# Low-part key tiles in the differential-attention score products, and the SBUF slots of the q/k and last conv-group value tiles

A Trainium2 kernel in Tile, reviewed for correctness before it was run.

## The reference

~~~python
import math
import jax, jax.numpy as jnp
from jax import lax
import numpy as np
D_MODEL = 2048
BATCH = 1
SEQ = 512
DEPTH = 1
CONV_WIDTH = D_MODEL // 2
ATTN_WIDTH = D_MODEL - CONV_WIDTH
DIFF_HEAD_DIM = 64
V_HEAD_DIM = 2 * DIFF_HEAD_DIM
N_DIFF_HEADS = ATTN_WIDTH // V_HEAD_DIM
CONV_KERNEL = 31
D_FF = -(-8 * D_MODEL // (3 * 256)) * 256
IN_WIDTH = 2 * CONV_WIDTH + 3 * ATTN_WIDTH
Q_BLOCK = 128
EPS = 1e-6
LN_EPS = 1e-5
kernel_name = "hymba_conformer_conv_diff_attn_swiglu"
def rmsnorm(x, g):
    xf = x.astype(jnp.float32)
    y = xf * lax.rsqrt(jnp.mean(xf * xf, axis=-1, keepdims=True) + EPS)
    return (y * g.astype(jnp.float32)).astype(x.dtype)
def conformer_conv(u, w_dw, b_dw, ln_g, ln_b):
    a, gate = jnp.split(u, 2, axis=-1)
    h = a * jax.nn.sigmoid(gate)
    h = jnp.pad(h, ((0, 0), (CONV_KERNEL - 1, 0), (0, 0)))
    h = lax.conv_general_dilated(
        h, w_dw[:, None, :], window_strides=(1,), padding='VALID',
        dimension_numbers=('NWC', 'WIO', 'NWC'),
        feature_group_count=CONV_WIDTH) + b_dw
    hf = h.astype(jnp.float32)
    mu = jnp.mean(hf, axis=-1, keepdims=True)
    var = jnp.mean(jnp.square(hf - mu), axis=-1, keepdims=True)
    hf = (hf - mu) * lax.rsqrt(var + LN_EPS) * ln_g.astype(jnp.float32) + ln_b.astype(jnp.float32)
    return jax.nn.silu(hf).astype(u.dtype)
def diff_attention(q, k, v, lam):
    seq = q.shape[1]
    scale = DIFF_HEAD_DIM ** -0.5
    outs = []
    for i in range(seq // Q_BLOCK):
        q0 = i * Q_BLOCK
        kend = q0 + Q_BLOCK
        qb = q[:, q0:kend]
        kb = k[:, :kend]
        vb = v[:, :kend]
        s = jnp.einsum('bqhcd,bkhcd->bhcqk', qb, kb).astype(jnp.float32) * scale
        qpos = q0 + jnp.arange(Q_BLOCK)[:, None]
        kpos = jnp.arange(kend)[None, :]
        s = jnp.where(kpos <= qpos, s, -jnp.inf)
        p = jax.nn.softmax(s, axis=-1)
        a = p[:, :, 0] - lam * p[:, :, 1]
        outs.append(jnp.einsum('bhqk,bkhd->bqhd', a.astype(v.dtype), vb))
    return jnp.concatenate(outs, axis=1)
def setup_inputs(seed: int = 0) -> dict:
    key = jax.random.key(seed)
    ks = jax.random.split(key, 20)
    f32 = jnp.float32
    nrm = lambda k, shape, s: jax.random.normal(k, shape, f32) * s
    return {
        "x": nrm(ks[0], (BATCH, SEQ, D_MODEL), 1.0),
        "norm1_g": 1.0 + nrm(ks[1], (DEPTH, D_MODEL), 0.02),
        "w_in": nrm(ks[2], (DEPTH, D_MODEL, IN_WIDTH), D_MODEL ** -0.5),
        "conv_w": nrm(ks[3], (DEPTH, CONV_KERNEL, CONV_WIDTH), CONV_KERNEL ** -0.5),
        "conv_b": nrm(ks[4], (DEPTH, CONV_WIDTH), 0.02),
        "conv_ln_g": 1.0 + nrm(ks[5], (DEPTH, CONV_WIDTH), 0.02),
        "conv_ln_b": nrm(ks[6], (DEPTH, CONV_WIDTH), 0.02),
        "lam_q1": nrm(ks[7], (DEPTH, DIFF_HEAD_DIM), 0.1),
        "lam_k1": nrm(ks[8], (DEPTH, DIFF_HEAD_DIM), 0.1),
        "lam_q2": nrm(ks[9], (DEPTH, DIFF_HEAD_DIM), 0.1),
        "lam_k2": nrm(ks[10], (DEPTH, DIFF_HEAD_DIM), 0.1),
        "subln_g": 1.0 + nrm(ks[11], (DEPTH, V_HEAD_DIM), 0.02),
        "w_out": nrm(ks[12], (DEPTH, D_MODEL, D_MODEL), D_MODEL ** -0.5),
        "norm2_g": 1.0 + nrm(ks[13], (DEPTH, D_MODEL), 0.02),
        "w_gate": nrm(ks[14], (DEPTH, D_MODEL, D_FF), D_MODEL ** -0.5),
        "w_up": nrm(ks[15], (DEPTH, D_MODEL, D_FF), D_MODEL ** -0.5),
        "w_down": nrm(ks[16], (DEPTH, D_FF, D_MODEL), D_FF ** -0.5),
        "final_g": 1.0 + nrm(ks[17], (D_MODEL,), 0.02),
    }
def reference(x, norm1_g, w_in, conv_w, conv_b, conv_ln_g, conv_ln_b,
              lam_q1, lam_k1, lam_q2, lam_k2, subln_g, w_out, norm2_g,
              w_gate, w_up, w_down, final_g):
    B, S, _ = x.shape
    c2 = 2 * CONV_WIDTH
    for l in range(DEPTH):
        lam_init = 0.8 - 0.6 * math.exp(-0.3 * l)
        h = rmsnorm(x, norm1_g[l])
        z = h @ w_in[l]
        u_conv = z[..., :c2]
        q = z[..., c2:c2 + ATTN_WIDTH].reshape(B, S, N_DIFF_HEADS, 2, DIFF_HEAD_DIM)
        k = z[..., c2 + ATTN_WIDTH:c2 + 2 * ATTN_WIDTH].reshape(B, S, N_DIFF_HEADS, 2, DIFF_HEAD_DIM)
        v = z[..., c2 + 2 * ATTN_WIDTH:].reshape(B, S, N_DIFF_HEADS, V_HEAD_DIM)
        conv_out = conformer_conv(u_conv, conv_w[l], conv_b[l], conv_ln_g[l], conv_ln_b[l])
        lam = (jnp.exp(jnp.sum(lam_q1[l].astype(jnp.float32) * lam_k1[l].astype(jnp.float32)))
               - jnp.exp(jnp.sum(lam_q2[l].astype(jnp.float32) * lam_k2[l].astype(jnp.float32)))
               + lam_init)
        o = diff_attention(q, k, v, lam)
        o = rmsnorm(o, subln_g[l]) * (1.0 - lam_init)
        attn_out = o.reshape(B, S, ATTN_WIDTH)
        mix = jnp.concatenate([conv_out, attn_out], axis=-1) @ w_out[l]
        x = x + mix
        h = rmsnorm(x, norm2_g[l])
        x = x + (jax.nn.silu(h @ w_gate[l]) * (h @ w_up[l])) @ w_down[l]
    return rmsnorm(x, final_g)
_first_inputs = setup_inputs
def setup_inputs(seed=0):
    import zlib
    import numpy as np
    out = dict(_first_inputs(seed))
    spreads = {}
    factors = {'norm1_g': 2.815,
     'conv_b': 3.78,
     'conv_ln_g': 5.96,
     'conv_ln_b': 6.963,
     'lam_k1': 3.034,
     'lam_q2': 7.799,
     'lam_k2': 8.0,
     'subln_g': 5.166,
     'norm2_g': 4.402,
     'final_g': 2.836}
    for name, (base, spread) in spreads.items():
        noise = np.random.default_rng([zlib.crc32(name.encode()), seed]).standard_normal(out[name].shape)
        drawn = base * np.exp(spread * noise) if base else spread * noise
        out[name] = __import__('jax').numpy.asarray(drawn.astype(out[name].dtype))
    for name, factor in factors.items():
        out[name] = (out[name] * factor).astype(out[name].dtype)
    return out
_narrow_inputs = setup_inputs
def setup_inputs(seed=0):
    out = dict(_narrow_inputs(seed))
    wider = {'conv_ln_g': 3.1,
     'lam_q1': 12.0,
     'lam_k1': 12.0,
     'lam_k2': 3.31,
     'subln_g': 3.07,
     'final_g': 3.18}
    for name, times in wider.items():
        mean = out[name].mean()
        out[name] = (mean + times * (out[name] - mean)).astype(out[name].dtype)
    return out
_drawn_inputs = setup_inputs
def setup_inputs(seed=0):
    import zlib
    import numpy as np
    out = dict(_drawn_inputs(seed))
    spreads = {}
    factors = {}
    for name, (base, spread) in spreads.items():
        noise = np.random.default_rng([zlib.crc32(name.encode()), seed]).standard_normal(out[name].shape)
        drawn = base * np.exp(spread * noise) if base else spread * noise
        out[name] = __import__('jax').numpy.asarray(drawn.astype(out[name].dtype))
    for name, factor in factors.items():
        out[name] = (out[name] * factor).astype(out[name].dtype)
    return out
~~~

## The kernel before

This version passed the check below.

~~~python
from collections import defaultdict, deque
from contextlib import ExitStack
import concourse.bass as bass
import concourse.tile as tile
from concourse import mybir
from concourse.masks import make_identity, make_causal_mask
from concourse._compat import with_exitstack
F32 = mybir.dt.float32
F32R = mybir.dt.float32r
I32 = mybir.dt.int32
AF = mybir.ActivationFunctionType
ALU = mybir.AluOpType
AX = mybir.AxisListType
P = 128
S = 512
TB = S // P
D = 2048
KT = D // P
CW = 1024
CT = CW // P
CK = 31
NH = 8
HD = 64
DFF = 5632
NPAIR = DFF // 256
EPS = 1e-6
LN_EPS = 1e-5
LAM_INIT = 0.8 - 0.6
NEG = -1e30
FF_BLOCKS = [5, 5, 5, 5, 2]
MIX0 = 80
STEP_US = 4.6
LN_WAIT = 3
C_G1, C_G2, C_GF, C_CB, C_LG, C_LB, C_SG, C_CW = 0, 16, 32, 48, 56, 64, 72, 73
NPAR = C_CW + CT * CK
@with_exitstack
def decoder_layer(ctx: ExitStack, tc, xT, w_in, w_out, w_gu, w_dn, par, lamv, out):
    nc = tc.nc
    const = ctx.enter_context(tc.tile_pool(name="const", bufs=1))
    regA = ctx.enter_context(tc.tile_pool(name="regA", bufs=1))
    regB = ctx.enter_context(tc.tile_pool(name="regB", bufs=1))
    wts = ctx.enter_context(tc.tile_pool(name="wts", bufs=1))
    small = ctx.enter_context(tc.tile_pool(name="small", bufs=2))
    ps = ctx.enter_context(tc.tile_pool(name="ps", bufs=1, space=bass.MemoryType.PSUM))
    def r32(ap):
        return ap.bitcast(F32)
    def mm_bank():
        return ps.tile([P, 512], F32, tag="mm", bufs=4, name="mm")
    def s_bank():
        return ps.tile([P, 512], F32, tag="s", bufs=2, name="s")
    def t_bank():
        return ps.tile([P, 512], F32, tag="t", bufs=2, name="t")
    keep = tc.keep_in_program_order
    def slotB(i, dt=F32):
        return regB.tile([P, 512], dt, tag=f"b{i}", name=f"b{i}")
    def slotA(i, dt=F32R):
        return regA.tile([P, 512], dt, tag=f"a{i}", name=f"a{i}")
    pp = const.tile([P, NPAR], F32, name="pp")
    nc.sync.dma_start(pp, par)
    ident = const.tile([P, P], F32, name="ident")
    make_identity(nc, ident)
    mask = const.tile([P, P], F32, name="mask")
    make_causal_mask(nc, mask, mask_val=NEG)
    ones = const.tile([P, P], F32, name="ones")
    nc.vector.memset(ones, 1.0)
    ones_cw = const.tile([P, 1], F32, name="ones_cw")
    nc.vector.memset(ones_cw, 1.0 / CW)
    warm = const.tile([P, 1], F32, name="warm")
    nc.scalar.activation(warm, ones[:, :1], AF.Square)
    eps_t = const.tile([P, 1], F32, name="eps_t")
    nc.vector.memset(eps_t, EPS)
    ones_d = const.tile([P, 1], F32, name="ones_d")
    nc.vector.memset(ones_d, 1.0 / D)
    rB = [const.tile([P, S], F32, name=f"rB{i}", tag="rB") for i in range(1)] + [None]
    rt1 = const.tile([P, TB], F32, name="rt1")
    def sq_tile():
        return wts.tile([P, S], F32, tag="sq", bufs=1, name="sq")
    def sum_tile():
        return wts.tile([P, S], F32, tag="sum", bufs=1, name="sum")
    def rsqrt_newton(y, ms, n):
        h = small.tile([P, n], I32, name=f"nh{n}", tag=f"nh{n}")
        nc.vector.tensor_scalar(h, ms.bitcast(I32), 1, None, op0=ALU.logical_shift_right)
        y0 = small.tile([P, n], I32, name=f"ny{n}", tag=f"ny{n}")
        nc.vector.tensor_scalar(y0, h, -1.0, float(0x5F3759DF), op0=ALU.mult, op1=ALU.add)
        cur = y0.bitcast(F32)
        for it in range(3):
            t = small.tile([P, n], F32, name=f"nt{n}", tag=f"nt{n}")
            nc.vector.scalar_tensor_tensor(t, cur, -0.5, cur, op0=ALU.mult, op1=ALU.mult)
            t2 = small.tile([P, n], F32, name=f"nu{n}", tag=f"nu{n}")
            nc.vector.tensor_tensor(t2, t, ms, op=ALU.mult)
            nxt = y if it == 2 else small.tile([P, n], F32, name=f"nz{n}", tag=f"nz{n}")
            nc.vector.scalar_tensor_tensor(nxt, t2, 1.5, cur, op0=ALU.add, op1=ALU.mult)
            cur = nxt
    def row_broadcast(dst, rt, then=None):
        diag = sq_tile()
        nc.vector.tensor_tensor(
            diag.rearrange("p (b t) -> p b t", b=TB),
            ident.unsqueeze(1).to_broadcast([P, TB, P]),
            rt.unsqueeze(2).to_broadcast([P, TB, P]),
            op=ALU.mult,
        )
        def product():
            b = t_bank()
            nc.tensor.matmul(b, lhsT=ones, rhs=diag, start=True, stop=True)
            nc.scalar.copy(dst(), b)
            if then is not None:
                then()
        later(1, product)
    def rstd_from_colsums(ssum, ones_col, eps, rt):
        b = t_bank()
        for tb in range(TB):
            nc.tensor.matmul(
                b[:, tb : tb + 1], lhsT=ssum[:, tb * P : (tb + 1) * P], rhs=ones_col, start=True, stop=True
            )
        ms = small.tile([P, TB], F32, name="ms", tag="ms")
        nc.vector.tensor_scalar(ms, b[:, :TB], eps, None, op0=ALU.add)
        rsqrt_newton(rt, ms, TB)
    def add_square(eng, acc, src):
        if acc is None:
            new = sum_tile()
            nc.scalar.activation(new, src, AF.Square)
            return new
        sq = sq_tile()
        nc.scalar.activation(sq, src, AF.Square)
        eng.tensor_tensor(acc, acc, sq, op=ALU.add)
        return acc
    def split(hi, lo, src):
        nc.scalar.copy(hi, src)
        nc.vector.tensor_tensor(lo, src, r32(hi), op=ALU.subtract)
    def load(src):
        t = wts.tile([P, 1024], F32, tag="raw", bufs=3, name="raw")
        nc.sync.dma_start(t, src)
        return t
    def split_w(t):
        wh = wts.tile([P, 1024], F32R, tag="wh", bufs=3, name="wh")
        wl = wts.tile([P, 1024], F32R, tag="wl", bufs=3, name="wl")
        split(wh, wl, t)
        credit[0] -= 1.15
        return wh, wl
    def mm3(acc, ah, al, bh, bl, first, last):
        nc.tensor.matmul(acc, lhsT=ah, rhs=bh, start=first, stop=False)
        nc.tensor.matmul(acc, lhsT=ah, rhs=bl, start=False, stop=False)
        nc.tensor.matmul(acc, lhsT=al, rhs=bh, start=False, stop=last)
    steps = []
    at = defaultdict(list)
    bg = deque()
    now = [0]
    credit = [0.0]
    def later(n, f):
        at[now[0] + n].append(f)
    def feature_group(src, hi, lo, post, k_first=False):
        accs = []
        for kc in range(4):
            for s in range(2):
                def run(wh, wl, kc=kc, s=s):
                    h3 = wh.rearrange("p (k c) -> p k c", k=4)
                    l3 = wl.rearrange("p (k c) -> p k c", k=4)
                    if kc == 0:
                        accs.extend([mm_bank(), mm_bank()])
                    order = [(c, k) for c in range(2) for k in range(4)]
                    if kc == 0 and k_first:
                        order.sort(key=lambda ck: ck[1])
                    for c, k in order:
                        kt = kc * 4 + k
                        cut = slice(c * P, (c + 1) * P)
                        mm3(
                            accs[s * 2 + c], h3[:, k, cut], l3[:, k, cut], hi[kt], lo[kt], kt == 0, kt == KT - 1
                        )
                last = kc == 3 and s == 1
                steps.append((src(kc, s), run, (lambda: post(accs)) if last else None))
    def block_group(src, n, hi, lo, post, tokens):
        accs = []
        for kc in range(n):
            def run(wh, wl, kc=kc):
                h3 = wh.rearrange("p (k c) -> p k c", k=2)
                l3 = wl.rearrange("p (k c) -> p k c", k=2)
                if kc == 0:
                    accs.extend(mm_bank() for _ in range(4))
                for i in range(4):
                    cut = slice(i * P, (i + 1) * P)
                    for k in range(2):
                        kt = kc * 2 + k
                        if tokens:
                            ops = hi[kt][:, cut], lo[kt][:, cut], h3[:, k], l3[:, k]
                        else:
                            ops = h3[:, k, cut], l3[:, k, cut], hi[kt], lo[kt]
                        mm3(accs[i], *ops, kt == 0, kt == 2 * n - 1)
            steps.append((src(kc), run, (lambda: post(accs)) if kc == n - 1 else None))
    xh = [None] * KT
    xl = [None] * KT
    mixh = [None] * KT
    mixl = [None] * KT
    ssum1 = [None]
    b = t_bank()
    for n in range(6):
        nc.tensor.matmul(b[:, :P], lhsT=ones, rhs=ones, start=True, stop=True)
    xraw = [None] * KT
    def load_xT(kt):
        xraw[kt] = slotB(kt)
        nc.sync.dma_start(xraw[kt], xT[kt])
    def split_xT(kt):
        g = pp[:, C_G1 + kt : C_G1 + kt + 1]
        xh[kt] = slotA(kt)
        xl[kt] = slotA(16 + kt)
        nc.scalar.activation(xh[kt], xraw[kt], AF.Copy, scale=g)
        nc.vector.scalar_tensor_tensor(xl[kt], xraw[kt], g, r32(xh[kt]), op0=ALU.mult, op1=ALU.subtract)
    def square_xT(kt):
        t = xraw[kt]
        nc.scalar.activation(t, t, AF.Square)
        if kt == 1:
            ssum1[0] = sum_tile()
        if kt >= 1:
            prev = xraw[0] if kt == 1 else ssum1[0]
            nc.gpsimd.tensor_tensor(ssum1[0], prev, t, op=ALU.add)
    def finish_rms1():
        rstd_from_colsums(ssum1[0], ones_d, EPS, rt1)
        compute_qscale()
        row_broadcast(lambda: rB[0], rt1)
    cacc = [None] * CT
    csum = [None]
    def conv_post(g):
        def post(accs):
            credit[0] -= 3.6
            value, gate = [], []
            for i in range(2):
                value.append(slotB(36 + 2 * g + i))
                nc.vector.tensor_tensor(value[i], accs[i], rB[0], op=ALU.mult)
            for i in range(2):
                gate.append(slotB(24 + i))
                nc.vector.tensor_tensor(gate[i], accs[2 + i], rB[0], op=ALU.mult)
                nc.scalar.activation(gate[i], gate[i], AF.Sigmoid)
            for i in range(2):
                ct = 2 * g + i
                av = value[i]
                nc.vector.tensor_tensor(av, av, gate[i], op=ALU.mult)
                cacc[ct] = slotB(ct)
                def tap(d, ct=ct, h=av):
                    j = CK - 1 - d
                    w = pp[:, C_CW + ct * CK + j : C_CW + ct * CK + j + 1]
                    c = cacc[ct]
                    if d == 0:
                        b = pp[:, C_CB + ct : C_CB + ct + 1]
                        keep(nc.vector.tensor_scalar(c, h, w, b, op0=ALU.mult, op1=ALU.add))
                    else:
                        keep(
                            nc.vector.scalar_tensor_tensor(
                                c[:, d:], h[:, : S - d], w, c[:, d:], op0=ALU.mult, op1=ALU.add
                            )
                        )
                for j in range(CK):
                    bg.append((0.65, lambda j=j, tap=tap: tap(j)))
                def add_sum(ct=ct):
                    if ct == 1:
                        csum[0] = sum_tile()
                    if ct >= 1:
                        prev = cacc[0] if ct == 1 else csum[0]
                        nc.gpsimd.tensor_tensor(csum[0], prev, cacc[ct], op=ALU.add)
                bg.append((0.0, add_sum))
            if g == 3:
                bg.append((0.0, lambda: later(LN_WAIT, ln_mean)))
        return post
    lnm = [None]
    lnr = [None]
    def ln_mean():
        b = t_bank()
        nc.tensor.matmul(b, lhsT=ones, rhs=csum[0], start=True, stop=True)
        lnm[0] = slotB(46)
        nc.scalar.activation(lnm[0], b, AF.Copy, scale=1.0 / CW)
        csum[0] = None
        for ct in range(CT):
            bg.append((0.6, lambda ct=ct: ln_center(ct)))
        bg.append((0.0, lambda: later(LN_WAIT, ln_rstd)))
    def ln_center(ct):
        keep(nc.vector.tensor_tensor(cacc[ct], cacc[ct], lnm[0], op=ALU.subtract))
        csum[0] = add_square(nc.gpsimd, csum[0], cacc[ct])
    def ln_rstd():
        rt = small.tile([P, TB], F32, name="rtln", tag="rtln")
        rstd_from_colsums(csum[0], ones_cw, LN_EPS, rt)
        def dst():
            lnr[0] = slotB(47)
            return lnr[0]
        row_broadcast(dst, rt, lambda: bg.extend((0.6, lambda ct=ct: ln_out(ct)) for ct in range(CT)))
    pending = set(range(CT))
    def ln_out(ct):
        pending.discard(ct)
        g = pp[:, C_LG + ct : C_LG + ct + 1]
        b = pp[:, C_LB + ct : C_LB + ct + 1]
        keep(nc.vector.scalar_tensor_tensor(cacc[ct], cacc[ct], g, lnr[0], op0=ALU.mult, op1=ALU.mult))
        nc.scalar.activation(cacc[ct], cacc[ct], AF.Silu, bias=b)
    lam = const.tile([P, 1], F32, name="lam")
    def compute_lam():
        lv = slotB(30)[:, : 4 * HD]
        nc.sync.dma_start(lv, lamv.partition_broadcast(P))
        l4 = lv.rearrange("p (a b d) -> p a b d", a=2, b=2)
        pr = slotB(31)[:, : 2 * HD].rearrange("p (a d) -> p a d", a=2)
        nc.vector.tensor_tensor(pr, l4[:, :, 0], l4[:, :, 1], op=ALU.mult)
        sm = small.tile([P, 2], F32, name="lsm", tag="lsm", bufs=1)
        nc.vector.tensor_reduce(sm, pr, axis=AX.X, op=ALU.add)
        ex = small.tile([P, 2], F32, name="lex", tag="lex", bufs=1)
        nc.scalar.activation(ex, sm, AF.Exp)
        nc.vector.tensor_tensor(lam, ex[:, 1:2], ex[:, 0:1], op=ALU.subtract)
        nc.vector.tensor_scalar(lam, lam, -LAM_INIT, None, op0=ALU.add)
    vt = {}
    attn = [None] * NH
    def v_post(half):
        def post(accs):
            for tb in range(TB):
                vt[half, tb] = slotB(16 + half * TB + tb)
                nc.scalar.activation(vt[half, tb], accs[tb], AF.Copy, scale=rt1[:, tb : tb + 1])
        return post
    qk = {}
    lo_rows, hi_rows = slice(0, HD), slice(HD, P)
    def qk_post(g):
        def post(accs):
            credit[0] -= 7.2
            for i in range(2):
                sl = [slotB(32 + n if n > 7 else 24 + n, F32R) for n in range(5 * i, 5 * i + 5)]
                q, k, kl = sl[0:2], sl[2:4], sl[4]
                acc = accs[i]
                nc.scalar.copy(q[0][lo_rows], acc[lo_rows])
                nc.scalar.copy(q[1][hi_rows], acc[hi_rows])
                nc.vector.tensor_tensor(q[0][hi_rows], acc[lo_rows], r32(q[0][lo_rows]), op=ALU.subtract)
                nc.vector.tensor_tensor(q[1][lo_rows], acc[hi_rows], r32(q[1][hi_rows]), op=ALU.subtract)
                qk[2 * g + i] = q, k, kl
            for i in range(2):
                q, k, kl = qk[2 * g + i]
                t = slotB(44 + i)
                nc.vector.tensor_tensor(t, accs[2 + i], rB[0], op=ALU.mult)
                for c, rows in ((0, lo_rows), (1, hi_rows)):
                    nc.scalar.copy(k[c][rows], t[rows])
                    nc.scalar.copy(k[c][hi_rows if c == 0 else lo_rows], t[rows])
                    nc.vector.tensor_tensor(kl[rows], t[rows], r32(k[c][rows]), op=ALU.subtract)
        return post
    class Head:
        pass
    heads = [Head() for _ in range(NH)]
    qscale = const.tile([P, 2, TB], F32, name="qscale")
    def compute_qscale():
        for n, sign in enumerate((1.0, -1.0)):
            nc.vector.tensor_scalar(qscale[:, n], rt1, sign * HD**-0.5, None, op0=ALU.mult)
    def scores(h, qb):
        H = heads[h]
        credit[0] -= 1.2 + 0.35 * qb
        q, k, kl = qk[h]
        kend = (qb + 1) * P
        n = max(kend, 2 * P)
        cols = slice(qb * P, kend)
        sb = [s_bank(), s_bank()]
        for c in range(2):
            nc.tensor.matmul(sb[c][:, :n], lhsT=q[c][:, cols], rhs=k[c][:, :n], start=True, stop=False)
        for c, rows in ((0, lo_rows), (1, hi_rows)):
            nc.tensor.matmul(sb[c][:, :n], lhsT=q[c][rows, cols], rhs=kl[rows, :n], start=False, stop=True)
        for c in range(2):
            nc.vector.tensor_tensor(sb[c][:, cols], sb[c][:, cols], mask, op=ALU.add)
        m = small.tile([P, 2], F32, name="m", tag="m", bufs=3)
        for c in range(2):
            nc.vector.tensor_reduce(m[:, c : c + 1], sb[c][:, :kend], axis=AX.X, op=ALU.max)
        nm = small.tile([P, 2], F32, name="nm", tag="nm", bufs=3)
        nc.vector.tensor_scalar(nm, m, qscale[:, 1, qb : qb + 1], None, op0=ALU.mult)
        p = []
        sums = small.tile([P, 2], F32, name="sums", tag="sums", bufs=3)
        for c in range(2):
            t = slotB(32 + 2 * (qb % 2) + c)
            nc.scalar.activation(
                t[:, :kend],
                sb[c][:, :kend],
                AF.Exp,
                bias=nm[:, c : c + 1],
                scale=qscale[:, 0, qb : qb + 1],
                accum_out=sums[:, c : c + 1],
            )
            p.append(t)
        rs = small.tile([P, 2], F32, name="rs", tag="rs", bufs=4)
        nc.vector.reciprocal(rs, sums)
        r2 = small.tile([P, 1], F32, name="r2", tag="r2", bufs=3)
        nc.vector.scalar_tensor_tensor(r2, rs[:, 1:2], sums[:, 0:1], lam, op0=ALU.mult, op1=ALU.mult)
        nc.vector.scalar_tensor_tensor(
            p[0][:, :kend], p[1][:, :kend], r2, p[0][:, :kend], op0=ALU.mult, op1=ALU.add
        )
        H.a = getattr(H, "a", {})
        H.a[qb] = p[0]
        H.rs = getattr(H, "rs", {})
        H.rs[qb] = rs[:, 0:1]
    def transpose_a(h, qb):
        H = heads[h]
        b = t_bank()
        for kb in range(qb + 1):
            nc.tensor.transpose(b[:, kb * P : (kb + 1) * P], H.a[qb][:, kb * P : (kb + 1) * P], ident)
        aT = slotB(36 + qb % 2)
        nc.scalar.copy(aT[:, : (qb + 1) * P], b[:, : (qb + 1) * P])
        H.aT = getattr(H, "aT", {})
        H.aT[qb] = aT
    def attend(h, qb):
        H = heads[h]
        b = t_bank()
        half, col = divmod(h, 4)
        for kb in range(qb + 1):
            nc.tensor.matmul(
                b[:, :P],
                lhsT=H.aT[qb][:, kb * P : (kb + 1) * P],
                rhs=vt[half, kb][:, col * P : (col + 1) * P],
                start=kb == 0,
                stop=kb == qb,
            )
        if qb == 0:
            H.o = slotB(38 + h % 2)
            H.oss = small.tile([P, TB], F32, name="oss", tag="oss", bufs=2)
        nc.vector.tensor_scalar(H.o[:, qb * P : (qb + 1) * P], b[:, :P], H.rs[qb], None, op0=ALU.mult)
        junk = wts.tile([P, P], F32, name="junk", tag="junk", bufs=1)
        nc.scalar.activation(junk, b[:, :P], AF.Square, scale=H.rs[qb], accum_out=H.oss[:, qb : qb + 1])
        if qb == TB - 1:
            ms = small.tile([P, TB], F32, name="ms", tag="ms")
            nc.vector.tensor_scalar(ms, H.oss, 1.0 / P, EPS, op0=ALU.mult, op1=ALU.add)
            rt = small.tile([P, TB], F32, name="rto", tag="rto")
            rsqrt_newton(rt, ms, TB)
            o3 = H.o.rearrange("p (b d) -> p b d", b=TB)
            nc.vector.tensor_tensor(o3, o3, rt.unsqueeze(2).to_broadcast([P, TB, P]), op=ALU.mult)
    def transpose_o(h):
        H = heads[h]
        b = t_bank()
        for qb in range(TB):
            nc.tensor.transpose(b[:, qb * P : (qb + 1) * P], H.o[:, qb * P : (qb + 1) * P], ident)
        attn[h] = slotB(8 + h)
        nc.vector.tensor_scalar(attn[h], b, pp[:, C_SG : C_SG + 1], 1.0 - LAM_INIT, op0=ALU.mult, op1=ALU.mult)
    def mix_split(kt):
        assert kt not in pending, kt
        src = cacc[kt] if kt < CT else attn[kt - CT]
        mixh[kt] = slotA(kt)
        mixl[kt] = slotA(16 + kt)
        split(mixh[kt], mixl[kt], src)
    xres = [None] * KT
    ssum2 = [None]
    h2h = [None] * KT
    h2l = [None] * KT
    def load_xres(cb):
        for f in range(4):
            kt = cb * 4 + f
            xres[kt] = slotB(kt)
            nc.sync.dma_start(xres[kt], xT[kt])
    def wout_post(cb):
        def post(accs):
            for f in range(4):
                kt = cb * 4 + f
                r = xres[kt]
                nc.vector.tensor_tensor(r, accs[f], r, op=ALU.add)
                g = pp[:, C_G2 + kt : C_G2 + kt + 1]
                h2h[kt] = slotB(16 + kt, F32R)
                h2l[kt] = slotB(32 + kt, F32R)
                nc.scalar.activation(h2h[kt], r, AF.Copy, scale=g)
                nc.vector.scalar_tensor_tensor(h2l[kt], r, g, r32(h2h[kt]), op0=ALU.mult, op1=ALU.subtract)
                ssum2[0] = add_square(nc.vector, ssum2[0], r)
            if cb == 3:
                later(3, finish_rms2)
        return post
    def finish_rms2():
        rt = small.tile([P, TB], F32, name="rt2", tag="rt2")
        rstd_from_colsums(ssum2[0], ones_d, EPS, rt)
        def dst():
            rB[1] = const.tile([P, S], F32, name="rB1", tag="rB")
            return rB[1]
        row_broadcast(dst, rt)
    hidh = {}
    hidl = {}
    def gu_post(pair, slot):
        def post(accs):
            gs, us = [], []
            for i in range(2):
                g = slotA(24 + i, F32)
                u = slotA(26 + i, F32)
                nc.vector.tensor_tensor(g, accs[i], rB[1], op=ALU.mult)
                nc.vector.tensor_tensor(u, accs[2 + i], rB[1], op=ALU.mult)
                nc.scalar.activation(g, g, AF.Silu)
                gs.append(g)
                us.append(u)
            for i in range(2):
                nc.vector.tensor_tensor(us[i], us[i], gs[i], op=ALU.mult)
                hidh[slot + i] = slotA(slot + i)
                hidl[slot + i] = slotA(12 + slot + i)
                split(hidh[slot + i], hidl[slot + i], us[i])
        return post
    def dn_post(cb):
        def post(accs):
            for f in range(4):
                r = xres[cb * 4 + f]
                nc.vector.tensor_tensor(r, accs[f], r, op=ALU.add)
        return post
    for g in range(4):
        feature_group(lambda kc, s, g=g: w_in[0][g, kc, s], xh, xl, conv_post(g), g == 0)
    block_group(lambda kc: w_in[1][0, kc], 8, xh, xl, v_post(0), True)
    block_group(lambda kc: w_in[1][1, kc], 8, xh, xl, v_post(1), True)
    for g in range(4):
        feature_group(lambda kc, s, g=g: w_in[2][g, kc, s], xh, xl, qk_post(g))
        end = len(steps)
        per = 1 if g < 3 else 2
        for u in range(8):
            h, qb = 2 * g + u // TB, u % TB
            n = end + u // per
            at[n].append(lambda h=h, qb=qb: scores(h, qb))
            at[n + 1].append(lambda h=h, qb=qb: transpose_a(h, qb))
            at[n + 2].append(lambda h=h, qb=qb: attend(h, qb))
            if qb == TB - 1:
                at[n + 3].append(lambda h=h: transpose_o(h))
                if h >= 4:
                    at[max(n + 3, MIX0)].append(lambda h=h: mix_split(CT + h))
    n0 = len(steps)
    assert n0 == MIX0
    for kt in range(CT + 4):
        at[n0 - 6 + 2 * (kt // 4) + kt % 4 // 2].append(lambda kt=kt: mix_split(kt))
    for cb in range(4):
        at[n0 + 8 * cb].append(lambda cb=cb: load_xres(cb))
        block_group(lambda kc, cb=cb: w_out[cb, kc], 8, mixh, mixl, wout_post(cb), False)
    pair0 = 0
    for n_pairs in FF_BLOCKS:
        for i in range(n_pairs):
            feature_group(
                lambda kc, s, pr=pair0 + i: w_gu[s][pr, kc], h2h, h2l, gu_post(pair0 + i, 2 * i)
            )
        if pair0 + n_pairs < NPAIR:
            for cb in range(4):
                block_group(
                    lambda kc, cb=cb, p0=pair0: w_dn[p0 + kc, cb], n_pairs, hidh, hidl, dn_post(cb), False
                )
        pair0 += n_pairs
    n_main = len(steps)
    LOAD_AHEAD, SPLIT_AHEAD = 3, 2
    TAIL = FF_BLOCKS[-1]
    raws, halves = {}, {}
    srcs = [step[0] for step in steps]
    srcs += [w_dn[NPAIR - TAIL + p, cb] for cb in range(4) for p in range(TAIL)]
    def ensure(i, cut=True):
        for j in range(len(raws), min(i + LOAD_AHEAD + 1, len(srcs))):
            raws[j] = load(srcs[j])
        if cut:
            for j in range(len(halves), min(i + SPLIT_AHEAD + 1, len(srcs))):
                halves[j] = split_w(raws[j])
    for n in range(2):
        load_xT(2 * n)
        raw = wts.tile([P, 1024], F32, tag="raw", bufs=3, name="raw")
        wh = wts.tile([P, 1024], F32R, tag="wh", bufs=3, name="wh")
        wl = wts.tile([P, 1024], F32R, tag="wl", bufs=3, name="wl")
        for half in range(2):
            cut = slice(half * 512, (half + 1) * 512)
            nc.sync.dma_start(raw[:, cut], steps[n][0][:, cut])
            if half == 0:
                load_xT(2 * n + 1)
        raws[n], halves[n] = raw, (wh, wl)
    for n in range(2):
        wh, wl = halves[n]
        for half in range(2):
            cut = slice(half * 512, (half + 1) * 512)
            if n == 0:
                split_xT(2 * half)
            split(wh[:, cut], wl[:, cut], raws[n][:, cut])
            if n == 0:
                split_xT(2 * half + 1)
    for kt in range(4, 8):
        load_xT(kt)
        split_xT(kt)
    raws[2] = load(steps[2][0])
    for kt in range(8, 12):
        load_xT(kt)
    raws[3] = load(steps[3][0])
    for kt in range(12, KT):
        load_xT(kt)
    at[1].append(lambda: [split_xT(kt) for kt in range(8, 12)])
    at[2].append(lambda: [split_xT(kt) for kt in range(12, 16)])
    for n in range(4):
        at[1 + n].append(lambda n=n: [square_xT(kt) for kt in range(4 * n, 4 * n + 4)])
    at[6].append(finish_rms1)
    compute_lam()
    for i in range(n_main):
        now[0] = i
        ensure(i)
        for f in at.pop(i, []):
            f()
        _, run, post = steps[i]
        run(*halves[i])
        if post is not None:
            post()
        credit[0] = min(credit[0] + STEP_US, STEP_US)
        while bg and credit[0] > 0:
            c, f = bg.popleft()
            f()
            credit[0] -= c
    assert not bg and not at, (len(bg), list(at))
    HS = S // 2
    LATE = (0, 1)
    POOL_OUT = (2, 5)
    warm2 = small.tile([P, 1], F32, name="warm2", tag="warm2")
    sqs = [[sum_tile()], [sq_tile()]]
    tails = {}
    def half_slice(half):
        return slice(half * HS, (half + 1) * HS)
    def tail_weights(cb):
        for p in range(TAIL):
            n = n_main + TAIL * cb + p
            if cb == 0:
                ensure(n - SPLIT_AHEAD)
                wh, wl = (t.rearrange("p (k c) -> p k c", k=2) for t in halves[n])
                tails.update({(cb, 2 * p + k): (wh[:, k], wl[:, k]) for k in range(2)})
                continue
            for k in range(2):
                b = 16 + 8 * (cb - 1) + 4 * p + 2 * k
                wh, wl = slotB(b, F32R), slotB(b + 1, F32R)
                split(wh, wl, raws[n][:, k * 512 : (k + 1) * 512])
                tails[cb, 2 * p + k] = wh, wl
    def products(half, kt):
        cut = half_slice(half)
        cb, f = divmod(kt, 4)
        c = slice(f * P, (f + 1) * P)
        acc = mm_bank()
        for k in range(2 * TAIL):
            wh, wl = tails[cb, k]
            mm3(acc[:, :HS], wh[:, c], wl[:, c], hidh[k][:, cut], hidl[k][:, cut], k == 0, k == 2 * TAIL - 1)
        r = xres[kt][:, cut]
        keep(nc.vector.tensor_tensor(r, acc[:, :HS], r, op=ALU.add))
        sq = sqs[half][0][:, :HS] if kt == 0 else slotB(40 + kt % 8)[:, :HS]
        keep(nc.scalar.activation(sq, r, AF.Square))
        if kt >= KT - LATE[half]:
            sqs[half].append(sq)
        elif kt > 0:
            total = sqs[half][0][:, :HS]
            keep(nc.gpsimd.tensor_tensor(total, total, sq, op=ALU.add))
        if kt // 2 in POOL_OUT:
            keep(nc.scalar.activation(r, r, AF.Copy, scale=pp[:, C_GF + kt : C_GF + kt + 1]))
    stats = [None, None]
    def finish(half):
        stat = t_bank()
        for n, t in enumerate(sqs[half]):
            for b in range(2):
                nc.tensor.matmul(
                    stat[:, b : b + 1],
                    lhsT=t[:, b * P : (b + 1) * P],
                    rhs=ones_d,
                    start=n == 0 and b == 0,
                    stop=n == LATE[half] and b == 1,
                )
        f = [small.tile([P, 2], F32, name=f"fin{n}", tag=f"fin{n}") for n in range(5)]
        keep(nc.scalar.activation(f[0], stat[:, :2], AF.Sqrt, bias=eps_t))
        keep(nc.vector.tensor_scalar(f[1], stat[:, :2], EPS, -0.5, op0=ALU.add, op1=ALU.mult))
        keep(nc.vector.reciprocal(f[2], f[0]))
        keep(nc.vector.tensor_tensor(f[3], f[1], f[2], op=ALU.mult))
        keep(nc.vector.tensor_tensor(f[3], f[3], f[2], op=ALU.mult))
        keep(nc.vector.scalar_tensor_tensor(f[4], f[3], 1.5, f[2], op0=ALU.add, op1=ALU.mult))
        diag = slotA(24 + half, F32)[:, :HS]
        keep(
            nc.vector.tensor_tensor(
                diag.rearrange("p (b t) -> p b t", b=2),
                ident.unsqueeze(1).to_broadcast([P, 2, P]),
                f[4].unsqueeze(2).to_broadcast([P, 2, P]),
                op=ALU.mult,
            )
        )
        stats[half] = diag
    rbs = [None, None]
    def spread(half):
        b = s_bank()
        nc.tensor.matmul(b[:, :HS], lhsT=ones, rhs=stats[half], start=True, stop=True)
        rb = slotA(26 + half, F32)[:, :HS]
        keep(nc.scalar.copy(rb, b[:, :HS]))
        rbs[half] = b[:, :HS], rb
    def outputs(half, n):
        cut = half_slice(half)
        y = slotA((16 if half else 4) + n, F32)
        for k in range(2):
            kt = 2 * n + k
            ks = slice(k * HS, (k + 1) * HS)
            yk = y[:, ks]
            if n in POOL_OUT:
                keep(nc.gpsimd.tensor_tensor(yk, xres[kt][:, cut], rbs[half][1], op=ALU.mult))
            else:
                g = pp[:, C_GF + kt : C_GF + kt + 1]
                keep(nc.vector.scalar_tensor_tensor(yk, xres[kt][:, cut], g, rbs[half][0], op0=ALU.mult, op1=ALU.mult))
            if half == 1 and n == 0:
                nc.sync.dma_start(out[half, n][:, ks], yk)
        if half == 0 or n > 0:
            nc.sync.dma_start(out[half, n], y)
    for kt in range(KT):
        if kt % 4 == 0:
            if kt == 0:
                tail_weights(0)
                keep(nc.scalar.activation(warm2, eps_t, AF.Sqrt))
            if kt < 12:
                ensure(n_main + TAIL * (kt // 4 + 1) + TAIL - 1 - LOAD_AHEAD, False)
                tail_weights(kt // 4 + 1)
        products(0, kt)
    for kt in range(KT):
        products(1, kt)
        if kt == 1:
            finish(0)
        if kt == 3:
            spread(0)
        if 4 <= kt < 12:
            outputs(0, kt - 4)
    finish(1)
    spread(1)
    for n in range(8):
        outputs(1, n)
def _layout(i):
    import numpy as np
    f = {k: np.asarray(v) for k, v in i.items()}
    x = f["x"][0]
    w_in = f["w_in"][0]
    def pairs(w):
        n = w.shape[1] // 256
        return w.reshape(4, 4, P, n, 256).transpose(3, 0, 2, 1, 4).reshape(n, 4, P, 1024)
    def blocks(w):
        n, m = w.shape[0] // 256, w.shape[1] // 512
        return w.reshape(n, 2, P, m, 512).transpose(3, 0, 2, 1, 4).reshape(m, n, P, 1024)
    conv = np.stack([pairs(w_in[:, :CW]), pairs(w_in[:, CW : 2 * CW])], axis=2)
    qk = np.stack([pairs(w_in[:, 2 * CW : 3 * CW]), pairs(w_in[:, 3 * CW : 4 * CW])], axis=2)
    col = lambda v: v.reshape(-1, P).T
    cw = f["conv_w"][0].T.reshape(CT, P, CK).transpose(1, 0, 2).reshape(P, CT * CK)
    par = np.concatenate(
        [
            col(f["norm1_g"][0]), col(f["norm2_g"][0]), col(f["final_g"]), col(f["conv_b"][0]), col(f["conv_ln_g"][0]),
            col(f["conv_ln_b"][0]), col(f["subln_g"][0]), cw,
        ],
        axis=1,
    )
    arrays = {
        "xT": x.T.reshape(KT, P, S),
        "w_conv": conv,
        "w_v": blocks(w_in[:, 4 * CW :]),
        "w_qk": qk,
        "w_out": blocks(f["w_out"][0]),
        "w_gate": pairs(f["w_gate"][0]),
        "w_up": pairs(f["w_up"][0]),
        "w_down": blocks(f["w_down"][0]).transpose(1, 0, 2, 3),
        "par": par,
        "lamv": np.concatenate([f[k][0] for k in ("lam_q1", "lam_k1", "lam_q2", "lam_k2")]),
    }
    return {k: np.ascontiguousarray(v) for k, v in arrays.items()}
def kernel(**inputs):
    import concourse.bacc as _bacc
    import concourse.tile as _tile
    from concourse import mybir as _mybir
    from concourse.bass_utils import run_bass_kernel_spmd as _run
    nc = _bacc.Bacc("TRN2", target_bir_lowering=False, num_devices=1)
    arrays = _layout(inputs)
    ap = {
        k: nc.dram_tensor(f"{k}_dram", a.shape, _mybir.dt.from_np(a.dtype), kind="ExternalInput").ap()
        for k, a in arrays.items()
    }
    out = nc.dram_tensor("out_dram", (2, 8, P, 512), F32, kind="ExternalOutput").ap()
    with _tile.TileContext(nc) as tc:
        decoder_layer(
            tc, ap["xT"], (ap["w_conv"], ap["w_v"], ap["w_qk"]), ap["w_out"],
            (ap["w_gate"], ap["w_up"]), ap["w_down"], ap["par"], ap["lamv"], out,
        )
    r = _run(nc, [{f"{k}_dram": a for k, a in arrays.items()}], core_ids=[0])
    y = r.results[0]["out_dram"].reshape(2, 8, P, 2, S // 2)
    return y.transpose(0, 4, 1, 3, 2).reshape(1, S, D)
~~~

## The change

The score product is computed from split operands: each head's q tile stacks its rounded part and its remainder over 128 partitions, and k is held as a rounded part plus a remainder. The change gives each of the two score components its own remainder tile `kl[c]`, duplicated in both partition halves. The second matmul then uses the whole array and also picks up the remainder-by-remainder term. Each head needs six tiles instead of five, so the q/k tiles spread to `b42` and `b43`. The last conv group's gated values move from there to `b14` and `b15`, which are idle between the input load and the attention outputs.

~~~diff
--- before.py
+++ after.py
@@ -222,9 +222,9 @@
         def post(accs):
             credit[0] -= 3.6
             value, gate = [], []
             for i in range(2):
-                value.append(slotB(36 + 2 * g + i))
+                value.append(slotB((36 if g < 3 else 8) + 2 * g + i))
                 nc.vector.tensor_tensor(value[i], accs[i], rB[0], op=ALU.mult)
             for i in range(2):
                 gate.append(slotB(24 + i))
                 nc.vector.tensor_tensor(gate[i], accs[2 + i], rB[0], op=ALU.mult)
@@ -313,10 +313,10 @@
     def qk_post(g):
         def post(accs):
             credit[0] -= 7.2
             for i in range(2):
-                sl = [slotB(32 + n if n > 7 else 24 + n, F32R) for n in range(5 * i, 5 * i + 5)]
-                q, k, kl = sl[0:2], sl[2:4], sl[4]
+                sl = [slotB(32 + n if n > 7 else 24 + n, F32R) for n in range(6 * i, 6 * i + 6)]
+                q, k, kl = sl[0:2], sl[2:4], sl[4:6]
                 acc = accs[i]
                 nc.scalar.copy(q[0][lo_rows], acc[lo_rows])
                 nc.scalar.copy(q[1][hi_rows], acc[hi_rows])
                 nc.vector.tensor_tensor(q[0][hi_rows], acc[lo_rows], r32(q[0][lo_rows]), op=ALU.subtract)
@@ -328,9 +328,10 @@
                 nc.vector.tensor_tensor(t, accs[2 + i], rB[0], op=ALU.mult)
                 for c, rows in ((0, lo_rows), (1, hi_rows)):
                     nc.scalar.copy(k[c][rows], t[rows])
                     nc.scalar.copy(k[c][hi_rows if c == 0 else lo_rows], t[rows])
-                    nc.vector.tensor_tensor(kl[rows], t[rows], r32(k[c][rows]), op=ALU.subtract)
+                    for to in (lo_rows, hi_rows):
+                        nc.vector.tensor_tensor(kl[c][to], t[rows], r32(k[c][rows]), op=ALU.subtract)
         return post
     class Head:
         pass
     heads = [Head() for _ in range(NH)]
@@ -347,10 +348,9 @@
         cols = slice(qb * P, kend)
         sb = [s_bank(), s_bank()]
         for c in range(2):
             nc.tensor.matmul(sb[c][:, :n], lhsT=q[c][:, cols], rhs=k[c][:, :n], start=True, stop=False)
-        for c, rows in ((0, lo_rows), (1, hi_rows)):
-            nc.tensor.matmul(sb[c][:, :n], lhsT=q[c][rows, cols], rhs=kl[rows, :n], start=False, stop=True)
+            nc.tensor.matmul(sb[c][:, :n], lhsT=q[c][:, cols], rhs=kl[c][:, :n], start=False, stop=True)
         for c in range(2):
             nc.vector.tensor_tensor(sb[c][:, cols], sb[c][:, cols], mask, op=ALU.add)
         m = small.tile([P, 2], F32, name="m", tag="m", bufs=3)
         for c in range(2):
~~~

## The check

The check is the build for the chip, then a run in the instruction-level simulator with its race detector on. The run must end, and the outputs must be finite and agree with the reference within bounds. The ways it can end:

A. it passes
B. a data race: two accesses to the same memory (SBUF, PSUM or DRAM) that nothing orders, a PSUM bank conflict among them
C. a semaphore race: a wait that different increments can meet, or an increment or clear that is not ordered with a wait and can change what the wait sees
D. deadlock or hang: instructions wait on each other for ever, whether the build finds the cycle, the simulator stops, or the run times out
E. NaN or inf turns up in an output or on the way
F. wrong values: finite, but they differ from the reference by more than the check allows
G. a read of memory that was never written or still holds another tile's data, or an access out of bounds
H. the build refuses the kernel: no space, an operand or instruction that the hardware rules do not allow, or a check of the builder such as low-precision accumulation
I. the chip stops the program with an error

## The review, before the run

**Slots 14 and 15 (most at risk).** `(36 if g < 3 else 8) + 2 * g + i` gives b36–b41 for g = 0..2 and b14, b15 for g = 3. Four tenants share b14 and b15.
- `xraw[14]`, `xraw[15]`: split at step 2 and squared and summed at step 4.
- Conv values: first written in `conv_post(3)` after step 31. That write reads `rB[0]`, which depends on the sum of all the squares, so it adds no new wait.
- `attn[6]`, `attn[7]`: `transpose_o` at steps 84 and 86.
- `xres[14]`, `xres[15]`: `load_xres(3)` at step 104, after both `mix_split` calls.

The taps that read the conv values run from `bg`. Groups hold 62 taps of 0.65, about 161 in all. A step leaves about 3.45 after one `split_w`, and four conv posts cost 3.6 each, so taps end near step 58. No charge in `credit` changed, so the trace order matches the passing version. `assert kt not in pending` at step 77 also forces all taps and `ln_out` calls to be traced before `attn[6]` exists. `cacc` stays in b0–b7.

**Slots 42 and 43.** The expression `32 + n if n > 7 else 24 + n` over n = 0..11 yields b24–b31 and b40–b43, with no repeats. The first head gets b24–b29, the second b30, b31 and b40–b43. Had the g = 3 values stayed in b42/b43, their taps would have outlived `qk_post(0)` at step 55; the move removes that collision. b40/b41 still follow conv group 2. Its taps end near step 46, and the old code made the same reuse at the same step. Nothing else uses b42/b43 until `h2l[10]` and `h2l[11]` at step 103, when all scores are finished. `t` uses b44/b45, the LN tiles b46/b47, p b32–b35, aT b36/b37 and o b38/b39.

**Reuse between q/k groups.** `scores` for group g runs at steps end to end+7, ahead of the post of step end+7 that writes group g+1. All readers of the one-buffer `kl` tiles precede their replacement. The last group has no successor; its scores end at step 83.

**Writes of `kl`.** For c = 0, `t[lo] - k[0][lo]` goes to both halves; for c = 1, `t[hi] - k[1][hi]` does. All 128 rows and 512 columns are written, so the read `kl[c][:, :n]` with n ≥ 256 meets no unwritten bytes. `k[c][rows]` is written by ScalarE first, and Tile orders the read.

**Operand rules.** Both SBUF inputs start at the same partition, so the Trainium skill's VectorE rule against inputs in different quadrants is respected. Only the output moves by 64 partitions, as the existing `q[0][hi_rows]` line already does. Output dtype is F32R, as before. No tag is new, so SBUF size is unchanged.

**Matmul algebra.** `q[0]` holds qh over ql and `q[1]` holds ql over qh. Both halves of `k[c]` are kh and both halves of `kl[c]` are kl. The two products sum to (qh+ql)·kh + (qh+ql)·kl. The old code omitted ql·kl, so the result is slightly closer to the reference. The order of halves in `q[1]` does not matter because the rhs is duplicated.

**PSUM.** Both matmuls for c are now adjacent in the same loop body: `start=True, stop=False`, then `start=False, stop=True`, same columns and same bank. `sb[0]` and `sb[1]` are separate banks, so neither group clears the other's accumulation bits. Mask, max and exp follow both groups.

**Order and deadlock.** No wait points from an earlier tenant to a later one. The `keep` chain on VectorE is unchanged, and taps allocate only `cacc`.

The place deserving the least trust is b14/b15, through the late conv taps; the assert and step numbers close it.

A 94%, B 1%, C 0.5%, D 1.5%, E 0.5%, F 1%, G 0.5%, H 0.9%, I 0.1%.

Forecast: A.

## The result

The version passed the check. It also gave the right result on a Trainium2 chip.

## An earlier try

An earlier version of this change deadlocked:

~~~text
DeadlockException: Deadlock detected!
Tile b0_4421 (needed by I-4422, InstDMACopy from kernel.py::439) is waiting for a slot of tag 'b0' (without tag= or offset=, a tile's tag is its name) of pool 'regB' (bufs=1); all of that tag's slots are held by b0_554.
Tile b1_4423 (needed by I-4424, InstDMACopy from kernel.py::439) is waiting for a slot of tag 'b1' (without tag= or offset=, a tile's tag is its name) of pool 'regB' (bufs=1); all of that tag's slots are held by b1_556.
Tile b2_4425 (needed by I-4426, InstDMACopy from kernel.py::439) is waiting for a slot of tag 'b2' (without tag= or offset=, a tile's tag is its name) of pool 'regB' (bufs=1); all of that tag's slots are held by b2_856.
Tile b3_4427 (needed by I-4428, InstDMACopy from kernel.py::439) is waiting for a slot of tag 'b3' (without tag= or offset=, a tile's tag is its name) of pool 'regB' (bufs=1); all of that tag's slots are held by b3_858.
Tile b4_5058 (needed by I-5059, InstDMACopy from kernel.py::439) is waiting for a slot of tag 'b4' (without tag= or offset=, a tile's tag is its name) of pool 'regB' (bufs=1); all of that tag's slots are held by b4_1153.
[cut]
~~~

From that version to this one:

~~~diff
--- before.py
+++ after.py
@@ -223,7 +223,7 @@
             credit[0] -= 3.6
             value, gate = [], []
             for i in range(2):
-                value.append(slotB(36 + 2 * g + i))
+                value.append(slotB((36 if g < 3 else 8) + 2 * g + i))
                 nc.vector.tensor_tensor(value[i], accs[i], rB[0], op=ALU.mult)
             for i in range(2):
                 gate.append(slotB(24 + i))
~~~

## Which parts matter

Each of these was run through the same check:

- the change without its part at lines 226 to 226 (from `value.append(slotB(36 + 2 * g + i))`) of the kernel before: deadlocked ("DeadlockException: Deadlock detected! / Tile b0_4421 (needed by I-4422, InstDMACopy from kernel.py::439) is waiting for a slot of tag 'b0' (without tag= or offset=, a tile's tag is its name) of pool 'regB' (bufs=1); all of that tag's slots are held by b0_554. / Tile b1_4423 (needed by I-4424, InstDMACopy from kernel.py::439) is waiting for a slot of tag 'b1' (without tag= or offset=, a tile's tag is its name) of pool 'regB' (bufs=1); all of that tag's slots are held by b1_556.")
- the change without its part at lines 317 to 318 (from `sl = [slotB(32 + n if n > 7 else 24 + n, F32R) for n in range(5 * i, 5`) of the kernel before: was refused by the build ("AssertionError: tensor_tensor free size mismatch: AP[0] has 1 elements per partition, AP[1] has 512 elements per partition /   line 747, in kernel: decoder_layer( /   line 579, in decoder_layer: post()")

## Why

**The move to b14 and b15 decides the outcome.** The earlier try and the run without the part at line 226 both deadlocked with the same first lines, and this version passes. The rest of the change asks for b42 and b43 in `qk_post`, where the last conv group's values used to sit (`36 + 2 * g + i` with g = 3).

**What collided, by count.** The conv taps are traced from `bg`, paid from `credit`.
- A normal step leaves 4.6 − 1.15 = 3.45. Step 7 leaves 4.45, and the posts at steps 15, 23 and 31 take 10.8 together.
- By the end of step 54 that is 4.45 + 47 × 3.45 − 10.8 = 155.8, or 240 of 248 taps at 0.65.
- Each channel tile has 31 taps, so tile 6 (then in b42) is finished. Tile 7 (then in b43) has eight taps left.
- `qk_post(0)` runs after step 55 and takes 7.2. With the charges of `scores`, the last eight taps are traced in about steps 57 to 60.

In the earlier try the waiter was therefore the second head's `kl[1]`, first written in `qk_post(0)`. The holder was tile 7's value in b43, allocated earlier in the code. The holder's last eight readers come later in the code than the waiter, and with `bufs=1` the slot is not free until they have run.

**How the cycle closes is inferred.** The taps read no `kl` tile. The likeliest remaining edge is `keep`, which holds each tap in program order; if that places it behind the earlier VectorE write of `kl[1]`, each side waits for the other. The printed part of the message does not show this edge.

The printed lines fit the consequence. Their waiters match `load_xres`: b0 to b3 close together, then b4 in a later group. The holders match the `cacc` tiles, which are earlier in the code. They stay held because the layer norm and `mix_split` cannot finish until the taps do.

**Why b14 and b15 are free.**
- `xraw[14]` and `xraw[15]` are last read in `square_xT`, traced at step 4. The new values are written after step 31.
- The last tap is traced near step 60. `attn[h] = slotB(8 + h)` first needs b14 at step 84 and b15 at step 86.
- `load_xres(3)` follows at step 104, after both `mix_split` calls.

Each earlier tenant's last reader precedes the next tenant's first writer in the code. A base that sent tile 7 to b35, where `scores(0, 1)` writes at step 57, would have put a new writer ahead of old readers again (not run).

**Reuse of `kl` between groups.** `scores` of the last unit of group 0 is traced at step 63, and `qk_post(1)` at the end of the same step. The margin is only the order inside one step: `at` functions, then `run`, then `post`.

**The values.** `for to in (lo_rows, hi_rows)` fills all 128 rows of each `kl[c]`. `q[c]` stacks the rounded part and the remainder, and both halves of `k[c]` and `kl[c]` repeat one component. The products sum to (qh + ql)·kh + (qh + ql)·kl. Filling one half would leave unwritten rows under a 128-row matmul; using `t[to]` would mix the components (neither run).

**PSUM.** `sb[0]` and `sb[1]` are separate tiles. Each gets `start=True`, then `start=False, stop=True` over the same columns.

The run that left out lines 317 to 318 was refused, because `kl` was then one tile and `kl[c]` indexed into it. It shows only that those lines belong together. Nothing shown settles whether the result is more accurate or the kernel faster.

## On a chip

This version also gave the right result on a Trainium2 chip, so the pass was not left to the simulator alone. The Trainium skill, page "VectorE: DVE Perf Modes", describes a possible hang when a Vector instruction has two SBUF inputs in different quadrants. In the new subtraction `t[rows]` and `k[c][rows]` start at the same partition and only the output moves, so that case does not arise; timing on the chip is not shown.

## The review in hindsight

The forecast was right. The deciding step was to list every tenant of b14 and b15 with its step, and to say of b42/b43 that "their taps would have outlived `qk_post(0)` at step 55; the move removes that collision". The earlier try and the run without line 226 bear this out.

Two details were loose. "taps end near step 58" is derived without naming the charges of `qk_post` and `scores`; counted through, the taps end near step 60. The review also spoke of b42 and b43 together, while only b43 still had taps to come. Neither changes the verdict, since b14 is first needed again at step 84. Under "Order and deadlock" the review could have asked what a `keep` on the late taps would do to a slot request traced before them; that is the likely edge in the failed try.

## What to carry to other kernels

When a change asks for more single-buffer slots, list for each new slot every earlier tenant and its last reader in the order in which the code emits instructions, deferred queues included. A new tenant written before an old tenant's last deferred reader can deadlock the build; moving the old tenant to an idle slot cured it here. The tiles named first in a deadlock message may only be downstream: look for the slot whose holder still has readers later in the code than the waiter.
